# A change to a kernel

A Trainium2 kernel in Tile. Each change is traced through the code before it is run; then its result is given, and at the end why.

## The inputs

From the reference program:

~~~python
D_MODEL = 1024
BATCH = 1
SEQ = 512
DEPTH = 1
MEM_LEN = 256
EPS = 1e-6
NEG_INF = -1e30
BIG = 1e30
NSA_HEADS = 16
NSA_GROUPS = 4
NSA_HPG = NSA_HEADS // NSA_GROUPS
NSA_DH = 64
NSA_SCALE = NSA_DH ** -0.5
CMP_BLOCK = 32
CMP_STRIDE = 16
CMP_HIDDEN = 128
SEL_BLOCK = 64
SEL_TOPK = 16
N_LOCAL_FORCED = 2
WINDOW = 512
SEL_QBLOCK = 32
WIN_QBLOCK = 128
ML_HEADS = 4
ML_DH = 128
ML_CHUNK = 64
CONV_WIDTH = 4
MEM_HEADS = 4
MEM_DH = 128
MEM_SCALE = MEM_DH ** -0.5
D_FF = -(-8 * D_MODEL // (3 * 256)) * 256
N_BRANCH = 3
NSA_Q = NSA_HEADS * NSA_DH
NSA_KV = NSA_GROUPS * NSA_DH
ML_W = ML_HEADS * ML_DH
MEM_W = MEM_HEADS * MEM_DH
IN_SPLITS = (NSA_Q, 6 * NSA_KV, 3 * NSA_HEADS, 3 * ML_W, 2 * ML_HEADS, ML_W, MEM_W, N_BRANCH * D_MODEL)
IN_WIDTH = NSA_Q + 6 * NSA_KV + 3 * NSA_HEADS + 3 * ML_W + 2 * ML_HEADS + ML_W + MEM_W + N_BRANCH * D_MODEL
DEPTH_2 = 2
N_MIXERS = 2
POOL_WINDOWS = (2, 4, 8, 16)
N_POOL_GROUPS = len(POOL_WINDOWS)
CONV_KERNEL = 31
LN_EPS = 1e-5
def setup_inputs(seed=0):
    out = dict(first_inputs(seed))
    for name, value in second_inputs(seed + 1).items():
        if name != "x":
            out[name + "_2"] = value
    return out
def setup_inputs(seed=0):
    import zlib
    import numpy as np
    out = dict(_drawn_inputs(seed))
    spreads = {}
    factors = {'cmp_pe_k': 64.0,
     'ml_conv_b': 16.502,
     'g_mem': 4.814,
     'pool_b_2': 5.307,
     'conv_b_pw1_2': 8.0,
     'conv_b_dw_2': 4.986,
     'conv_ln_g_2': 3.067,
     'conv_ln_b_2': 8.0,
     'conv_b_pw2_2': 5.831,
     'cmp_w1_k': 3.752,
     'cmp_w2_k': 3.827,
     'cmp_pe_v': 8.0,
     'ml_head_g': 7.723}
    for name, (base, spread) in spreads.items():
        noise = np.random.default_rng([zlib.crc32(name.encode()), seed]).standard_normal(out[name].shape)
        drawn = base * np.exp(spread * noise) if base else spread * noise
        out[name] = __import__('jax').numpy.asarray(drawn.astype(out[name].dtype))
    for name, factor in factors.items():
        out[name] = (out[name] * factor).astype(out[name].dtype)
    return out
~~~

## The kernel

This version passes the check below. Parts that the changes do not touch are left out, as marked.

~~~python
from contextlib import ExitStack
import concourse.bass as bass
import concourse.tile as tile
from concourse import mybir
from concourse._compat import with_exitstack
from concourse.masks import make_identity
F32 = mybir.dt.float32
F32R = mybir.dt.float32r
BF16 = mybir.dt.bfloat16
AF = mybir.ActivationFunctionType
OP = mybir.AluOpType
AX = mybir.AxisListType
PSUM = bass.MemoryType.PSUM
P = 128
S = 512
D = 1024
KD = 8
NF = 22
NEG = -1.0e30
EPS = 1e-6
LN_EPS = 1e-5
ML_SC = 128.0 ** -0.5
TOK = {None: slice(0, 512), 0: slice(0, 256), 1: slice(256, 512)}
_VECS = [
    ("g_pre_mix", 8), ("g_mem", 8), ("g_post_mix", 8), ("g_pre_ffn", 8), ("g_post_ffn", 8),
    ("norm_g", 48), ("pool_b", 8), ("pool_scale", 8), ("b_pw1", 16), ("w_dw", 248), ("b_dw", 8),
# ... lines 27 to 35 left out
class WUnit:
    def __init__(self, src, kt, n, use, raw=False):
        self.src, self.kt, self.n, self.use, self.raw = src, kt, n, use, raw
class Group:
    def __init__(self, units):
        self.units = units
class Halves:
    def __init__(self, units, ahead, lag, turn=False):
        self.units, self.ahead, self.lag, self.turn = units, ahead, lag, turn
class Mix:
    def __init__(self, units, gen, n, drain=False):
        self.units, self.gen, self.n, self.drain = [u for u in units if u is not None], gen, n, drain
class Side:
    def __init__(self, gen, n=None):
        self.gen, self.n = gen, n
class Emit:
    RAW_AHEAD = 5
    SPLIT_AHEAD = 3
    BUFS = 5
    def __init__(self, nc, stage):
        self.nc, self.stage = nc, stage
        self.raw, self.sp = {}, {}
        self.units = []
        self.dma_i = self.split_i = 0
        self.deferred, self.lows = [], []
        self.lag = 0
    def _dma(self, i):
        u = self.units[i]
        pool, n = (self.early, 2) if u.raw else (self.stage, 3)
        t = pool.tile([P, KD, P], F32, tag="raw", name="raw", bufs=n)
        flat = t.rearrange("p k n -> p (k n)")
        src = u.src if isinstance(u.src, list) else [u.src]
        n = u.kt * u.n // len(src)
        for j, s in enumerate(src):
            self.nc.sync.dma_start(out=flat[:, j * n:(j + 1) * n], in_=s)
        self.raw[i] = flat[:, 0:u.kt * u.n]
    def _split(self, i):
        u = self.units[i]
# ... lines 74 to 81 left out
        fn = lambda: self.nc.vector.tensor_tensor(out=lo[:, 0:n], in0=r, in1=hi[:, 0:n].bitcast(F32), op=OP.subtract)
        if self.lag:
            self.lows.append([i, self.lag, fn])
# ... lines 85 to 90 left out
    def add(self, items):
        self.units = []
        for it in items:
            for u in it.units if isinstance(it, Mix) else [it]:
                self.units += u.units if isinstance(u, (Group, Halves)) else [u] if isinstance(u, WUnit) else []
        self.items = items
    def advance(self, i, ahead):
        while self.split_i < min(i + 1 + ahead, len(self.units)):
# ... lines 99 to 103 left out
        while self.dma_i < min(i + 1 + self.RAW_AHEAD, len(self.units)):
            self._dma(self.dma_i)
            self.dma_i += 1
    def prefetch(self, n):
        while self.dma_i < min(n, len(self.units)):
            self._dma(self.dma_i)
            self.dma_i += 1
    def defer(self, n, fn):
        self.deferred.append([n, fn])
# ... lines 113 to 129 left out
    def halves(self, u):
        at, ops = self.cur, []
        for i in range(len(u.units)):
# ... lines 133 to 136 left out
        lag, self.lag = self.lag, u.lag
        last = self.cur - 1
        for hf in range(2):
            self.advance(last, u.ahead[hf])
            gens = [v.use(*o, hf) for v, o in zip(u.units, ops)]
            i = 0
            while any(gens):
                g = gens[i]
                if g is not None:
# ... lines 146 to 151 left out
                    except StopIteration:
                        gens[i] = None
                        if hf:
                            self.advance(last, u.ahead[2 + i])
                i = (i + 1) % len(gens)
        self.lag = lag
    def steps(self, units):
        for u in units:
            if isinstance(u, Halves):
                yield from self.halves(u)
                continue
            gens = []
            for i, v in enumerate(u.units if isinstance(u, Group) else [u]):
                self.advance(self.cur, 0 if i else self.SPLIT_AHEAD)
# ... lines 166 to 178 left out
    def pull(gen, n):
        k = 0
        while n is None or k < n:
# ... lines 182 to 186 left out
    def run(self):
        self.cur = 0
        for it in self.items:
            if isinstance(it, (WUnit, Group, Halves)):
                self.pull(self.steps([it]), None)
            elif isinstance(it, Mix):
                total = sum(u.kt for u in it.units)
                done = at = 0
                for _ in self.steps(it.units):
                    at += 1
                    want = at * it.n // total
# ... lines 198 to 201 left out
            elif isinstance(it, Side):
                self.pull(it.gen, it.n)
            else:
                it()
        self.flush()
class Ring:
    def __init__(self, slots):
        self.slots, self.i = slots, 0
    def tile(self, shape, dtype, tag, name):
        pool, tag = self.slots[self.i % len(self.slots)]
# ... lines 212 to 219 stand in the diff
        t = M.np.tile([P, 4], F32, tag="ty", name="warm", bufs=2)
        M.nc.scalar.activation(out=t[:, 0:1], in_=M.eps_t, func=AF.Abs_reciprocal_sqrt)
    def early(self, hf, n):
        M = self.M
        def f():
            self.ps[hf] = M.psm.tile([P, S], F32, tag="mm", name="ps_tn")
            M.tok_sums(self.ps[hf], 0, [M.acc[0]], last=False, tiles=(2 * hf, 2 * hf + 1))
        M.em.defer(n, f)
    def close(self, hf, n):
        M = self.M
# ... lines 230 to 245 stand in the diff
            t = M.fp.tile([P, S], F32, tag="ft", name="ft", bufs=2)[:, cs]
            x = M.x[m][:, cs]
            nc.vector.scalar_tensor_tensor(out=t, in0=self.y[m][:, cs], scalar=M.vec(self.g, m),
                                           in1=self.ps[hf][:, 0:S // 2], op0=OP.mult, op1=OP.mult)
            (nc.gpsimd if m % 2 else nc.vector).tensor_tensor(out=x, in0=x, in1=t, op=OP.add)
            nc.scalar.activation(out=M.xh[m][:, cs], in_=x, func=AF.Identity, scale=M.vec(self.g_next, m))
        if m > 1:
            nc.vector.scalar_tensor_tensor(out=M.xl[m - 2][:, cs], in0=M.x[m - 2][:, cs],
                                           scalar=M.vec(self.g_next, m - 2), in1=M.xh[m - 2][:, cs].bitcast(F32),
                                           op0=OP.mult, op1=OP.subtract)
class Model:
    def __init__(self, ctx, tc, a, out):
        self.ctx, self.tc, self.nc, self.a, self.out = ctx, tc, tc.nc, a, out
        self.base = ctx.enter_context(tc.tile_pool(name="base", bufs=1))
        self.stage = ctx.enter_context(tc.tile_pool(name="stage", bufs=1))
        self.em = Emit(self.nc, self.stage)
        self.xh = [None] * KD
        self.xl = [None] * KD
        self.mqk, self.qm, self.qs, self.sg, self.so, self.sqk = {}, {}, {}, {}, {}, {}
        self.y = [None] * KD
        self.o = [None, None]
        self.ps_tn = None
# ... lines 268 to 276 left out
    def proj(self, out, hi, lo, xh, xl, k0=0, start=True, stop=True, cs=slice(None)):
# ... lines 278 to 282 left out
    def split(self, hi, lo, src, scale=None):
        nc = self.nc
        if scale is None:
            nc.scalar.copy(hi, src)
            nc.vector.tensor_tensor(out=lo, in0=src, in1=hi.bitcast(F32), op=OP.subtract)
        else:
            nc.scalar.activation(out=hi, in_=src, func=AF.Copy if isinstance(scale, float) else AF.Identity,
                                 scale=scale)
            nc.vector.scalar_tensor_tensor(out=lo, in0=src, scalar=scale, in1=hi.bitcast(F32),
                                           op0=OP.mult, op1=OP.subtract)
    def xslot(self, k):
# ... lines 294 to 300 stand in the diff
            nc.scalar.activation(out=self.acc[0], in_=src, func=AF.Square)
        else:
# ... lines 303 to 309 stand in the diff
        for _ in self.newton_steps(*a):
            pass
    def newton_steps(self, R, y, v, add, mul):
        nc = self.nc
        nc.vector.scalar_tensor_tensor(out=R, in0=v, scalar=add, in1=y, op0=OP.add, op1=OP.mult)
        yield
        nc.vector.scalar_tensor_tensor(out=R, in0=R, scalar=-0.5 * mul, in1=y, op0=OP.mult, op1=OP.mult)
        yield
        nc.vector.scalar_tensor_tensor(out=R, in0=R, scalar=1.5, in1=y, op0=OP.add, op1=OP.mult)
        yield
    def rsqrt(self, R, ps, n, dim, eps):
        y = self.np.tile([P, S], F32, tag="rs", name="ry", bufs=1)[:, 0:n]
        self.nc.scalar.activation(out=y, in_=ps, func=AF.Abs_reciprocal_sqrt, scale=1.0 / dim,
                                  bias=self.eps_t if eps == EPS else self.lneps_t)
        self.newton(R[:, 0:n], y, ps, dim * eps, 1.0 / dim)
    def rstd(self, acc, n=S, eps=EPS, dim=D, out=None, ps=None):
        acc = acc if isinstance(acc, list) else [acc]
        ps = self.psm.tile([P, S], F32, tag="mm", name="ps_n") if ps is None else ps
        for i, t in enumerate(acc):
            self.mm(ps[:, 0:n], self.ones, t, i == 0, i == len(acc) - 1)
        R = out if out is not None else self.np.tile([P, S], F32, tag="R", name="R", bufs=2)
        self.rsqrt(R, ps[:, 0:n], n, dim, eps)
        return R
    def norm_tile(self, m, x, g, gi, acc=True):
        hi, lo = self.xslot(m)
        self.split(hi, lo, x, self.vec(g, gi))
        if acc:
            self.sq_acc(x, m)
    def set_R(self):
        nc = self.nc
        nc.vector.tensor_tensor(out=self.acc[0], in0=self.acc[0], in1=self.acc[1], op=OP.add)
        self.R = self.rstd(self.acc[0])
    def tok_sums(self, ps, c, srcs, first=True, last=True, tiles=(0, 1, 2, 3)):
        for j, t in enumerate(srcs):
# ... lines 344 to 357 stand in the diff
        self.tok_sums(self.ps_tn, 0, [self.acc[0]], last=False)
        t = self.np.tile([P, 4], F32, tag="ty", name="warm", bufs=2)
        self.nc.scalar.activation(out=t[:, 0:1], in_=self.eps_t, func=AF.Abs_reciprocal_sqrt)
    def tok_rstd(self):
        if self.ps_tn is None:
            self.tok_start()
        self.tok_sums(self.ps_tn, 0, self.acc[1:], first=False)
        R = self.tok_rsqrt(self.ps_tn[:, 0:4], EPS, D)
        self.ps_tn = None
        return R
    def spread(self, R, ps=None):
        ps = self.psm.tile([P, S], F32, tag="mm", name="ps_r") if ps is None else ps
# ... lines 370 to 376 stand in the diff
        def f_units(f):
            def gate(hi, lo, hf=None):
                if not hf:
                    st["g", f] = self.pmm.tile([P, S], F32, tag="mm", name="ps_g")
                cs = TOK[hf]
                yield from self.proj(st["g", f][:, cs], hi, lo, self.xh, self.xl, cs=cs)
            def up(hi, lo, hf=None):
                if not hf:
                    st["u", f] = self.pmm.tile([P, S], F32, tag="mm", name="ps_u")
                ps, cs = st["u", f], TOK[hf]
# ... lines 387 to 389 left out
                if "R" in st:
                    act(ps)
                else:
                    late.append(lambda: act(ps))
            def act(ps):
                t = self.fp.tile([P, S], F32, tag="ft", name="ft", bufs=2)
                nc.vector.tensor_tensor(out=t, in0=st.pop(("g", f)), in1=self.R, op=OP.mult)
# ... lines 397 to 399 left out
                nc.vector.tensor_tensor(out=u, in0=ps, in1=self.R, op=OP.mult)
# ... lines 401 to 405 left out
            return [WUnit(win[2 * f], KD, P, gate), WUnit(win[2 * f + 1], KD, P, up)]
        def d_units(half):
            items = []
            f0 = half * 11
            for mp in range(4):
                for kp, (k0, k1) in enumerate(((0, 6), (6, 11))):
                    for m in (2 * mp, 2 * mp + 1):
                        def use(hi, lo, m=m, kp=kp, k0=k0):
                            if kp == 0:
                                st[m] = self.pmm.tile([P, S], F32, tag="mm", name="ps_d")
                            yield from self.proj(st[m], hi, lo, hh[f0:f0 + 11], hl[f0:f0 + 11], k0=k0,
                                      start=kp == 0, stop=kp == 1)
                            if kp == 1:
                                evict(half, m, st.pop(m))
                        items.append(WUnit(wdn[half, m][:, k0 * P:k1 * P], k1 - k0, P, use))
            if after and half:
                items[12:] = [Halves(last_units(), (2, 2, 3, 3, 3), 4)]
            return items
        def last_units():
            ms = (KD - 2, KD - 1)
            def part(hi, lo, hf, m, k0, k1):
                cs = TOK[hf]
                if m == ms[1] and hf == k0 == 0:
                    after.warm()
                if k0 == 0:
                    st["d", m, hf] = self.pmm.tile([P, S], F32, tag="mm", name="ps_d")[:, 0:S // 2]
                yield from self.proj(st["d", m, hf], hi, lo, hh[11:], hl[11:], k0=k0, start=k0 == 0, stop=k1 == 11, cs=cs)
                if k1 == 11:
                    evict(1, m, st.pop(("d", m, hf)), hf)
            def rest(hi, lo, hf):
                after.early(hf, (8, 12)[hf])
                for i, m in enumerate(ms):
                    yield from part(hi[:, 3 * i:3 * i + 3], lo[:, 3 * i:3 * i + 3], hf, m, 8, 11)
                after.close(hf, (4, 8)[hf])
            us = [WUnit(wdn[1, m][:, 0:8 * P], 8, P, lambda hi, lo, hf, m=m: part(hi, lo, hf, m, 0, 8)) for m in ms]
            return us + [WUnit([wdn[1, m][:, 8 * P:] for m in ms], 6, P, rest)]
        def norm():
            self.set_R()
            st["R"] = self.R
# ... lines 445 to 457 stand in the diff
                                           op0=OP.mult, op1=OP.add)
            if half == 1:
                if g is None:
# ... lines 461 to 473 stand in the diff
                ps = self.pmm.tile([P, S], F32, tag="mm", name="ps_o")
                cs = TOK[hf]
                n = cs.stop - cs.start
# ... lines 477 to 499 stand in the diff
                y[m] = self.fp.tile([P, S], F32, tag=f"dw{m}", name="yo")
# ... lines 501 to 508 stand in the diff
        def z_unit(g):
            def use(hi, lo):
                zp[g] = [self.pmm.tile([P, 2, 256], F32, tag="mm", name="ps_z") for _ in range(2)]
                for i in range(4):
                    for k in range(2):
                        cs = slice(i * P, (i + 1) * P)
                        self.mm3(zp[g][i // 2][:, i % 2, :], self.xh[2 * g + k][:, cs], self.xl[2 * g + k][:, cs],
                                 hi[:, k, :], lo[:, k, :], k == 0, k == 1)
                    yield
            return WUnit(a["poolw"][g], 2, 256, use)
        def prep():
            st["R"] = self.tok_rstd()
            st["sc"] = self.fp.tile([P, KD], F32, name="psc")
            st["bs"] = self.fp.tile([P, KD], F32, name="pbs")
            o = VOFF["pool_scale"]
            for g in range(4):
                nc.vector.tensor_scalar(out=st["sc"][:, 2 * g:2 * g + 2],
# ... lines 526 to 529 left out
        def z_evict(g):
            for b in range(2):
# ... lines 532 to 534 left out
                for t in range(2):
                    nc.scalar.activation(out=zh[:, t, :], in_=zp[g][b][:, t, :], func=AF.Identity,
                                         scale=st["R"][:, 2 * b + t:2 * b + t + 1])
                for t in range(2):
                    nc.vector.scalar_tensor_tensor(out=zl[:, t, :], in0=zp[g][b][:, t, :],
                                                   scalar=st["R"][:, 2 * b + t:2 * b + t + 1],
                                                   in1=zh[:, t, :].bitcast(F32), op0=OP.mult, op1=OP.subtract)
        def window(g):
# ... lines 543 to 546 left out
            for m in ms:
                ps[m] = self.pmm.tile([P, S], F32, tag="mm", name="ps_p")
                cs = slice((m % 2) * P, (m % 2) * P + P)
# ... lines 550 to 559 left out
            for m in ms:
                nc.vector.tensor_tensor(out=ps[m][:, 0:w // 2], in0=ps[m][:, 0:w // 2], in1=self.edge[:, g, 0:w // 2],
                                        op=OP.mult)
                if w > 2:
                    es = slice(S - (w // 2 - 1), S)
                    nc.vector.tensor_tensor(out=ps[m][:, es], in0=ps[m][:, es], in1=self.edge[:, g, 8:8 + w // 2 - 1],
                                            op=OP.mult)
            for m in ms:
                nc.vector.scalar_tensor_tensor(out=self.x[m], in0=ps[m], scalar=st["sc"][:, m:m + 1], in1=self.x[m],
                                               op0=OP.mult, op1=OP.add)
                hi, _ = self.xslot(m)
                nc.scalar.activation(out=hi, in_=self.x[m], func=AF.Identity, scale=self.vec(g_next, gi_next + m))
            for m in ms:
                nc.vector.scalar_tensor_tensor(out=self.xl[m], in0=self.x[m], scalar=self.vec(g_next, gi_next + m),
                                               in1=self.xh[m].bitcast(F32), op0=OP.mult, op1=OP.subtract)
# ... lines 575 to 586 stand in the diff
            bw = self.fp.tile([P, S], F32R, tag=f"dw{g}", name="bw")
            bn = self.fp.tile([P, 288], F32R, tag=f"dw{4 + g}", name="bn")
            self.nc.gpsimd.dma_start(out=bw, in_=self.a["band"][g][:, 0:S])
            self.nc.gpsimd.dma_start(out=bn, in_=self.a["band"][g][:, S:])
            self.band.append((bw, bn))
    def wide(self, tag, dt):
        return self.fp.tile([P, 544], dt, tag=tag, name=tag, bufs=13)
    def conv_items(self, g_next, gi_next):
        nc, a = self.nc, self.a
        PAD = 15
        W = S + 2 * PAD
        st, dw = {}, [None] * KD
        def a_use(hi, lo):
            st["a"] = self.pmm.tile([P, S], F32, tag="mm", name="ps_a")
            yield from self.proj(st["a"], hi, lo, self.xh, self.xl)
        def g_use(hi, lo, m):
            ps = self.pmm.tile([P, S], F32, tag="mm", name="ps_b")
            yield from self.proj(ps, hi, lo, self.xh, self.xl)
            t = self.fp.tile([P, S], F32, tag="ft", name="ft", bufs=2)
            nc.vector.tensor_tensor(out=t, in0=ps, in1=self.R, op=OP.mult)
# ... lines 607 to 609 left out
            nc.vector.tensor_tensor(out=u, in0=st["a"], in1=self.R, op=OP.mult)
# ... lines 611 to 619 left out
        def taps(m, n_pe):
# ... lines 621 to 627 left out
            pt = self.pmm.tile([P, S], F32, tag="mm", name="ps_t")
# ... lines 629 to 650 left out
        def finish(m):
# ... lines 652 to 654 left out
            if m == 0:
                st["d0"] = self.fp.tile([P, S], F32R, tag="fh", name="d0", bufs=2)
                nc.scalar.copy(st["d0"], d)
                pk = self.pmm.tile([P, S], F32, tag="mm", name="ps_k")
                self.mm(pk, self.mean_r, st["d0"], True, True)
                nc.vector.tensor_tensor(out=d, in0=pk, in1=d, op=OP.add)
            self.sq_acc(d, m)
# ... lines 662 to 674 left out
        def ln():
            ps = self.psm.tile([P, S], F32, tag="mm", name="ps_m")
            self.tok_sums(ps, 0, [st["mu"]], last=False)
            self.tok_sums(ps, 4, [self.acc[0]], first=False, last=False)
            finish(KD - 1)
            self.tok_sums(ps, 0, [dw[KD - 1]], first=False, last=False)
            self.tok_sums(ps, 4, [self.acc[1]], first=False)
            mv = self.fp.tile([P, 4], F32, name="ln_mu")
            va = self.fp.tile([P, 4], F32, name="ln_va")
            nc.vector.tensor_scalar(out=mv, in0=ps[:, 0:4], scalar1=1.0 / D, scalar2=None, op0=OP.mult)
# ... lines 685 to 687 left out
            mu = self.spread(mv)
            rs = self.spread(self.tok_rsqrt(va, LN_EPS, D))
# ... lines 690 to 709 left out
        def done(ps, m):
            nc.vector.scalar_tensor_tensor(out=self.x[m], in0=ps, scalar=self.vec("b_pw2", m), in1=self.x[m],
                                           op0=OP.add, op1=OP.add)
            self.norm_tile(m, self.x[m], g_next, gi_next + m)
        items = [prep]
# ... lines 715 to 718 left out
        for m in range(KD):
            pair = [WUnit(a["pw1"][2 * m], KD, P, a_use),
                    WUnit(a["pw1"][2 * m + 1], KD, P, lambda hi, lo, m=m: g_use(hi, lo, m))]
            if m == 0:
                items += [lambda: self.em.defer(12, self.set_R), Group(pair)]
# ... lines 724 to 728 left out
        for m in range(KD):
            def use(hi, lo, m=m):
                ps = self.pmm.tile([P, S], F32, tag="mm", name="ps_c")
                yield from self.proj(ps, hi, lo, [st["h", k] for k in range(KD)], [st["l", k] for k in range(KD)])
                self.em.defer(1, lambda: done(ps, m)) if m < KD - 1 else done(ps, m)
            pw2.append(WUnit(a["pw2"][m], KD, P, use))
        return items + [Group(pw2[0:3])] + pw2[3:]
    def final_tile(self, m):
        nc = self.nc
        if m == KD - 1:
            self.sq_acc(self.x[m], m)
        t = self.fp.tile([P, S], F32, tag="ft", name="ft", bufs=2)
        nc.scalar.activation(out=t, in_=self.x[m], func=AF.Identity, scale=self.vec("final_g", m))
        if m < KD - 1:
            self.sq_acc(self.x[m], m)
        def turn():
            ps = self.pmm.tile([P, 4, P], F32, tag="mm", name="ps_f")
# ... lines 746 to 754 left out
        if m < KD - 1:
            self.em.defer(4, turn)
        else:
            self.turn = turn
        if m == KD - 2:
            self.em.defer(5, self.tok_start)
    def final_items(self):
        nc = self.nc
        def fin():
            self.em.flush()
            R = self.tok_rstd()
            self.turn()
            for i in range(4):
                r = R[:, i:i + 1]
# ... lines 769 to 783 left out
        for hf in range(2):
            nc.sync.dma_start(out=self.mt[:, 4 * hf:4 * hf + 4, :],
                              in_=a["memT"][hf * 512:(hf + 1) * 512, :].rearrange("(k p) n -> p k n", p=P))
    def mem_prep(self):
# ... lines 788 to 790 left out
        sq = [None] * 4
        for k in range(KD):
# ... lines 793 to 795 left out
            if k % 2:
                i = k // 2
                sq[i] = self.mp.tile([P, 2, 256], F32, tag=f"a{4 + i}", name="msq")
                nc.scalar.activation(out=sq[i], in_=mt[:, 2 * i:2 * i + 2, :], func=AF.Square)
                if i:
                    nc.vector.tensor_tensor(out=sq[0], in0=sq[0], in1=sq[i], op=OP.add)
        self.msq = sq[0]
    def mem_norm(self):
        self.Rm = self.t0.tile([P, 256], F32, name="Rm")
        self.rstd([self.msq[:, i, :] for i in range(2)], n=256, out=self.Rm,
                  ps=self.ppv.tile([P, S], F32, tag="pv", name="ps_n"))
# ... lines 807 to 811 left out
    def mem_units(self):
        nc, a = self.nc, self.a
        items = []
        for h in range(8):
            def use(hi, lo, h=h):
                ps = (self.pmm.tile([P, S], F32, tag="mm", name="ps_mk") if h % 5 < 2 else
                      self.psc.tile([P, S], F32, tag="sc", name="ps_mk"))
                yield from self.proj(ps[:, 0:256], hi, lo, self.mh, self.ml)
                self.em.defer(2, lambda: evict(ps, h))
            def evict(ps, h):
                t = self.t0.tile([P, 256], F32, tag="mt", name="mt", bufs=3)
                nc.vector.tensor_tensor(out=t, in0=ps[:, 0:256], in1=self.Rm, op=OP.mult)
                if h < 4:
                    self.em.defer(2, lambda: self.split(self.mk_h[:, h, :], self.mk_l[:, h, :], t))
                    return
                def turn(c=h - 4):
                    pt = self.ptr.tile([P, S], F32, tag="tr", name="ps_mv")
                    pv = pt[:, 0:256].rearrange("p (t n) -> p t n", t=2)
                    for i in range(2):
                        nc.tensor.transpose(pv[:, i, :], t[:, i * P:(i + 1) * P], self.ident)
                    cs = slice(c * P, (c + 1) * P)
                    self.split(self.mv_h[:, :, cs], self.mv_l[:, :, cs], pv)
                self.em.defer(10, turn)
# ... lines 835 to 841 left out
    def x_prep(self):
        nc, mp = self.nc, self.mp
        acc = mp.tile([P, S], F32, tag="a0", name="xsq")
        xg = [mp.tile([P, 4, S], F32, tag=t, name="xg") for t in ("bh", "bl")]
        for m in range(KD):
            self.xh[m] = xg[m // 4][:, m % 4, :]
            nc.scalar.activation(out=self.xh[m], in_=self.x0[m], func=AF.Identity, scale=self.vec("g_pre_mix", m))
            t = acc if m == 0 else mp.tile([P, S], F32, tag=f"a{1 + m % 3}", name="xsq")
            nc.scalar.activation(out=t, in_=self.x0[m], func=AF.Square)
            if m:
                nc.vector.tensor_tensor(out=acc, in0=acc, in1=t, op=OP.add)
        self.xsq = acc
    def x_norm(self):
        self.R = self.rstd(self.xsq, ps=self.ppv.tile([P, S], F32, tag="pv", name="ps_n"))
    def x_scale(self):
        nc = self.nc
        t = [None] * KD
        for m in range(KD + 2):
            if m < KD:
                t[m] = self.t0.tile([P, S], F32, tag="xn", name="xn", bufs=3)
                nc.vector.scalar_tensor_tensor(out=t[m], in0=self.x0[m], scalar=self.vec("g_pre_mix", m), in1=self.R,
# ... lines 863 to 870 left out
    def feat(self, idx, evict):
        def use(hi, lo):
            ps = self.pmm.tile([P, S], F32, tag="mm", name="ps_z")
            yield from self.proj(ps, hi, lo, self.xh, self.xl)
            self.em.defer(2, lambda: evict(ps))
        return WUnit(self.a["wz"][idx], KD, P, use)
    def tok(self, idx, evict, pool, src=None, raw=False):
        nc = self.nc
        def use(hi, lo):
            ps = self.pmm.tile([P, S], F32, tag="mm", name="ps_t")
# ... lines 881 to 887 left out
            if raw:
                nc.vector.tensor_tensor(out=z, in0=ps, in1=self.R, op=OP.mult)
            else:
                nc.scalar.copy(z, ps)
            def turn():
                pt = self.ptr.tile([P, 4, P], F32, tag="tr", name="ps_tt")
                for i in range(4):
                    nc.tensor.transpose(pt[:, i, :], z[:, i * P:(i + 1) * P], self.ident)
                evict(pt)
            self.em.defer(3, turn)
        return WUnit(self.a["wz"][idx] if src is None else src, KD, P, use, raw)
    def gates_evict(self, pv):
        nc, mp = self.nc, self.mp
        self.gsig = mp.tile([P, 4, 48], F32, name="gsig")
        nc.scalar.activation(out=self.gsig, in_=pv[:, :, 0:48], func=AF.Tanh, scale=0.5)
        nc.vector.tensor_scalar(out=self.gsig, in0=self.gsig, scalar1=0.5, scalar2=0.5, op0=OP.mult, op1=OP.add)
        self.gf = self.mkp.tile([P, 4, 8], F32, name="gf")
        nc.vector.tensor_tensor(out=self.gf, in0=pv[:, :, 48:56],
                                in1=self.gateb.unsqueeze(1).to_broadcast([P, 4, 8]), op=OP.add)
    def gates_log(self):
# ... lines 908 to 910 left out
        ab, e, z, z2, acc = sm("g_ab"), sm("g_e"), sm("g_z"), sm("g_z2"), sm("g_acc")
# ... lines 912 to 917 left out
        nc.vector.memset(acc, 1.0 / 19.0)
# ... lines 919 to 927 left out
        for n in (17, 15, 13, 11, 9, 7, 5, 3, 1):
            nc.vector.tensor_tensor(out=acc, in0=acc, in1=z2, op=OP.mult)
            yield
            nc.vector.tensor_scalar(out=acc, in0=acc, scalar1=1.0 / n, scalar2=None, op0=OP.add)
            yield
        nc.vector.tensor_tensor(out=acc, in0=acc, in1=z, op=OP.mult)
        nc.vector.tensor_scalar(out=lf, in0=f_, scalar1=0.0, scalar2=None, op0=OP.min)
        yield
        nc.vector.scalar_tensor_tensor(out=lf, in0=acc, scalar=-2.0, in1=lf, op0=OP.mult, op1=OP.add)
    def gates_side(self):
# ... lines 938 to 940 left out
        ps = self.psc.tile([P, S], F32, tag="sc", name="ps_gate")
# ... lines 942 to 954 left out
        pr = self.psc.tile([P, S], F32, tag="sc", name="ps_rows")
# ... lines 956 to 967 left out
        pm = self.psc.tile([P, S], F32, tag="sc", name="ps_mx")
# ... lines 969 to 986 left out
        for i in range(3):
            for t in range(i + 1, 4):
                src = wx[:, i, :] if t == i + 1 else self.wb[i, t - 1]
# ... lines 990 to 996 left out
        pr2 = self.psc.tile([P, S], F32, tag="sc", name="ps_rows2")
# ... lines 998 to 1024 left out
    def ml_qk_evict(self, ps, h, which):
# ... lines 1026 to 1040 left out
        def halves():
# ... lines 1042 to 1052 left out
        cs = slice(h * P, (h + 1) * P)
        self.split(self.vh[:, :, cs], self.vl[:, :, cs], pv)
    def ml_head(self, h):
# ... lines 1056 to 1058 left out
        da = self.psc.tile([P, S], F32, tag="sc", name="ps_da")
        dm = self.psc.tile([P, S], F32, tag="sc", name="ps_dm")
# ... lines 1061 to 1074 left out
        def halves(j):
# ... lines 1076 to 1083 left out
            pss = self.ptr.tile([P, S], F32, tag="tr", name="ps_s")
# ... lines 1085 to 1091 left out
        pe = self.psc.tile([P, S], F32, tag="sc", name="ps_nm")
# ... lines 1093 to 1096 left out
    def ml_head_b(self, h):
        nc, t1 = self.nc, self.t1
        sqh, sql, ex = self.sqk.pop(h)
        num = self.ppv.tile([P, S], F32, tag="pv", name="ps_num")
        den = self.psc.tile([P, S], F32, tag="sc", name="ps_den")
# ... lines 1102 to 1110 left out
        sq = t1.tile([P, S], F32, tag="msqn", name="msqn", bufs=1)
# ... lines 1112 to 1115 left out
        pq = self.psc.tile([P, S], F32, tag="sc", name="ps_ms")
# ... lines 1117 to 1128 left out
    def ml_final(self, hs):
        nc = self.nc
        for h in hs:
            v, ng = self.nv.pop(h)
            R = self.mp.tile([P, S], F32, tag=f"y{4 + h}", name="mfr")
# ... lines 1134 to 1154 left out
    def cmp_side(self):
        nc, a, t2 = self.nc, self.a, self.t2
        for kv in "kv":
            w1, w2 = self.w1[kv]
            o = VOFF["pe_" + kv]
            src = self.cmpA[kv].rearrange("p g (n b) -> p g n b", b=8)
# ... lines 1161 to 1166 left out
            ph = self.psc.tile([P, S], F32, tag="sc", name="ps_h")
# ... lines 1168 to 1180 left out
            po = self.psc.tile([P, S], F32, tag="sc", name="ps_kc")
# ... lines 1182 to 1197 left out
    def mem_pair(self, h0):
        nc, t2 = self.nc, self.t2
        sc = 128.0 ** -0.5
# ... lines 1201 to 1205 left out
            ps = self.psc.tile([P, 2, 256], F32, tag="sc", name="ps_ms")
# ... lines 1207 to 1234 left out
            pt = self.ptr.tile([P, 2, 256], F32, tag="tr", name="ps_mt")
# ... lines 1236 to 1249 left out
            po = self.ppv.tile([P, S], F32, tag="pv", name="ps_mo")
# ... lines 1251 to 1255 left out
        def halves(i):
# ... lines 1257 to 1292 left out
    def nsa_group(self, g):
# ... lines 1294 to 1297 left out
        def c_score():
            kc = self.kc[:, g].rearrange("p c n -> p (c n)")
            cs = t3.tile([P, S], F32, tag="cpf", name="cs")
            for i in range(0, 4, 2):
                pc = self.psc.tile([P, 2, 4, 64], F32, tag="sc", name="ps_c")
# ... lines 1303 to 1326 left out
        def c_turn():
            pt = self.ptr.tile([P, S], F32, tag="tr", name="ps_ct")
# ... lines 1329 to 1337 left out
        prob, ptile, acc = {}, {}, {}
        def score(n):
            j, b, i = steps[n]
            w = (i + 1) * P
            ps = self.psc.tile([P, S], F32, tag="sc", name="ps_sc")
            xs = slice(i * P, (i + 1) * P)
# ... lines 1344 to 1361 left out
        def recip(n):
            p, sm = prob[n]
            rc = t3.tile([P, 1], F32, tag="src", name="src", bufs=4)
# ... lines 1365 to 1373 left out
        def turn(n):
# ... lines 1375 to 1377 left out
            ps = self.ptr.tile([P, S], F32, tag="tr", name="ps_tr")
# ... lines 1379 to 1381 left out
        def evict(n):
# ... lines 1383 to 1389 left out
            cs_ = slice((i % 2) * P, (i % 2) * P + P)
# ... lines 1391 to 1395 left out
        def pv(j, b, hf):
            th, tl = ptile.pop((j, b, hf))
            if b == 0 and hf == 0:
                acc[j] = self.ppv.tile([P, S], F32, tag="pv", name="ps_pv")
            o = acc[j]
            if b == 1 and hf == 0:
                rs = slice(32 * j, 32 * j + 32)
# ... lines 1403 to 1406 left out
            for s in range(n_s):
                c0 = P if s == n_s - 1 else 0
                v = self.vs[:, 2 * s + b].rearrange("p c d -> p (c d)")
                for pt in (th, tl):
                    self.mm(o[:, hf * 256 + c0:hf * 256 + 256], v, pt[:, s, c0:],
                            pt is th and b == hf == s == 0, pt is tl and b == 1 and hf == 1 and s == n_s - 1)
            if b == 1 and hf == 1:
                r = slice(64 * (j % 2), 64 * (j % 2) + 64)
# ... lines 1415 to 1417 left out
                late.append((n + EV[0], lambda: nc.scalar.copy(y[r], o[64:128])))
                late.append((n + EV[1], lambda: nc.vector.tensor_tensor(out=y[r], in0=o[0:64], in1=y[r], op=OP.add)))
                late.append((n + EV[2], lambda: self.split(yh[t][r], yl[t][r], y[r])))
        N = len(steps)
        late = []
        EV = (1, 1, 2)
        stages = ((score, 0), (turn, 4), (recip, 3), (rowmax, 1), (scale, 3), (evict, 5), (low, 5), (expo, 2))
        for n in range(N + 6):
            for f, lag in stages:
                if 0 <= n - lag < N:
                    f(n - lag)
            if n in extra:
                extra[n]()
            if n >= 6 and steps[n - 6][2] % 2 == 1:
                j, b, i = steps[n - 6]
                pv(j, b, i // 2)
            for d in [d for d in late if d[0] <= n]:
                late.remove(d)
                d[1]()
            yield
        for d in late:
            d[1]()
    def sig_unit(self, b, m, store):
        def evict(ps):
            self.sg[m] = store(m)
            self.nc.scalar.activation(out=self.sg[m], in_=ps, func=AF.Tanh, scale=0.5)
        return self.feat(40 + 8 * b + m, evict)
    def proj_unit(self, name, idx, m, hl, first, last=False):
        nc = self.nc
        def use(hi, lo):
            ps = self.pmm.tile([P, S], F32, tag="mm", name="ps_pj")
            yield from self.proj(ps, hi, lo, *hl())
            self.em.defer(2, lambda: done(ps))
        def done(ps):
# ... lines 1452 to 1458 left out
            if last:
                self.em.defer(3, lambda: self.split(*self.xslot(m), self.y[m], 0.5))
        return WUnit(self.a[name][idx], 4, P, use)
    def merge_items(self, b, name, hl, first, store, batch):
        items = []
# ... lines 1464 to 1468 left out
    def consts(self):
# ... lines 1470 to 1475 left out
        nc.vector.memset(self.eps_t, EPS)
# ... lines 1477 to 1512 left out
    def mix_items(self):
        a, tc = self.a, self.tc
        pools = {}
        def opn(name, attr, **kw):
            def f():
                p = tc.tile_pool(name=name, **kw)
                setattr(self, attr, p.__enter__())
# ... lines 1520 to 1525 left out
        def both():
            a, b = self.x_scale(), self.gates_log()
            while a or b:
                a = a if a and next(a, 0) is None else None
# ... lines 1530 to 1532 left out
                for _ in range(3):
                    b = b if b and next(b, 0) is None else None
                    yield
            while b and next(b, 0) is None:
                yield
        lag = lambda n: lambda: setattr(self.em, "lag", n)
        items = [lag(3)]
        RX, RM, XS = 13, 4, 10
        def head():
            for at, n in (("ppv", 1), ("psc", 3), ("ptr", 2), ("pmm", 2)):
                opn(at, at, bufs=n, space=PSUM)()
# ... lines 1544 to 1546 left out
            self.np = self.em.early = self.t0
            self.x0 = [None] * KD
            self.x_load(range(0, 1))
            self.em.prefetch(1)
            self.x_load(range(1, 4))
            self.em.prefetch(2)
            self.x_load(range(4, KD))
            self.em.prefetch(3)
            self.mem_load()
            self.em.prefetch(5)
# ... lines 1557 to 1561 left out
        vml = [self.tok(h, lambda pv, h=h: self.vml_evict(pv, h), "t0" if h < 2 else "t1") for h in range(4)]
        items += [head, lambda: self.em.defer(RX, self.x_norm),
                  Group([self.tok(None, self.gates_evict, "t0", src=a["wzg"], raw=True),
                         self.tok(0, lambda pv: self.vml_evict(pv, 0), "t0", raw=True)]), self.ml_consts,
                  lambda: self.em.defer(RM, self.mem_norm), Mix(mem, both(), XS + 27, True)] + vml[1:2]
        items += [self.em.flush, cls("t0"), opn("t1", "t1", bufs=1), self.ml_tri, lag(0)]
# ... lines 1568 to 1582 left out
        items += [self.em.flush, cls("t1"), opn("t2", "t2", bufs=1), self.cmp_alloc]
# ... lines 1584 to 1601 left out
        items += [self.em.flush, cls("t2"), cls("mkp"), opn("t3", "t3", bufs=1)]
# ... lines 1603 to 1621 left out
        items += [self.em.flush, cls("t3"), cls("mp")]
        def rings():
            self.psm = Ring([(self.ppv, "pv"), (self.psc, "sc")])
            self.pmm = Ring([(self.psc, "sc")] * 2 + [(self.ptr, "tr")] * 2 + [(self.pmm, "mm")] * 2)
        items += [rings]
        self.psum_close = [cls(n) for n in ("pmm", "ptr", "psc", "ppv")]
        return [it for it in items if it is not None]
    def open8(self):
        self.pmm = self.psm = self.ctx.enter_context(self.tc.tile_pool(name="pmm8", bufs=8, space=PSUM))
# ... lines 1631 to 1663 left out
        return self.t3.tile([P, S], F32, tag=f"z{m}", name="z")
    def build(self, part):
        tc, a = self.tc, self.a
        def later():
            self.fp = self.ctx.enter_context(tc.tile_pool(name="fp", bufs=1))
            self.np = self.fp
            self.x = [self.fp.tile([P, S], F32, tag=f"x{m}", name="x") for m in range(KD)]
            for m in range(KD):
                self.nc.scalar.dma_start(out=self.x[m], in_=a["xT"][m * P:(m + 1) * P, :])
        def dump(src):
            def f():
# ... lines 1675 to 1680 stand in the diff
        else:
            items = self.mix_items()
            if part == "y":
                items = items[:-3] + [dump(lambda m: self.y[m])] + items[-3:]
            else:
                items += [later] + self.out_items()
                if part == "mix":
                    items += [dump(lambda m: self.x[m])]
                else:
                    items += self.ffn1()
# ... lines 1691 to 1697 stand in the diff
            items += self.conv_items("norm_g", 40)
            items += self.ffn2(1, 1, None, 0)
            items += self.final_items()
            if part is None:
                items += self.psum_close
        self.em.add(items)
        self.em.run()
@with_exitstack
def tile_kernel(ctx, tc, a, out, part=None):
    ctx.enter_context(tc.manual_schedule())
    M = Model(ctx, tc, a, out)
    M.consts()
    M.build(part)
def _pack(inp):
# ... lines 1712 to 1753 left out
    o["f1in"] = gate_up(f("w_ffn_in")[0])
    o["f1dn"] = down(f("w_ffn_down")[0])
    o["f2in"] = np.stack([gate_up(fi[i, j]) for i in range(2) for j in range(2)])
    o["f2dn"] = np.stack([down(fo[i, j]) for i in range(2) for j in range(2)])
# ... lines 1758 to 1769 left out
    o["pw1"] = np.stack([cols(w1[:, :D]), cols(w1[:, D:])], 1).reshape(16, P, KD * P)
    o["pw2"] = cols(f("conv_w_pw2_2")[0])
    v = {
        "g_pre_mix": f("g_pre_mix"), "g_mem": f("g_mem"), "g_post_mix": f("g_post_mix"),
        "g_pre_ffn": f("g_pre_ffn"), "g_post_ffn": f("g_post_ffn"), "norm_g": f("norm_g_2"),
# ... lines 1775 to 1782 left out
def kernel(**inputs):
# ... lines 1784 to 1791 left out
    out = nc.dram_tensor("out_0_dram", (S, D), F32, kind="ExternalOutput").ap()
# ... lines 1793 to 1796 left out
~~~

## The check

Each version is built for the chip and then run in the instruction-level simulator with its race detector on. The run must end, and the outputs must be finite and agree with the reference within bounds. A version can fail by a data race, a semaphore race, a deadlock, NaN or inf, wrong values, a read of memory that it has not written, or a refusal by the build. The simulator fills memory that was never written with NaN and refuses most reads of bytes that still belong to an earlier tile. Tile gives a tile its slot at its first write; tiles of one tag take their slots in the order in which the code first writes them, while other ready work may be reordered; a deadlock over slots is found when the kernel is built. The race detector takes semaphore waits and drains, with what follows from them, as order. Queue order serves between TensorE's matmuls and transposes, except in the row-tile case below; on another engine it does not order a compute instruction's write after an earlier compute instruction's read, whatever the distance. It also counts as data races, when nothing orders them, two engines on one PSUM bank and 32-partition quadrant, reads included; two matmuls from different row tiles of one tiling mode into one bank and quadrant; and two Pool instructions in which different Q7 cores both read or both write the same 16 partitions, the cores being counted from each operand's start partition. A wait on an engine's compute instruction covers its earlier compute instructions. Most reads of SBUF or PSUM bytes last written under another tensor's name are refused, padding included.

## Change 1, to the kernel above

~~~diff
--- before.py
+++ after.py
@@ -212,8 +212,8 @@
         self.i += 1
         return pool.tile(shape, dtype, tag=tag, name=name)
 class PostNorm:
-    def __init__(self, M, y, g, g_next, second):
-        self.M, self.y, self.g, self.g_next, self.second = M, y, g, g_next, second
+    def __init__(self, M, y, g, g_next, second, sq):
+        self.M, self.y, self.g, self.g_next, self.second, self.sq = M, y, g, g_next, second, sq
         self.ps = [None, None]
     def warm(self):
         M = self.M
@@ -230,16 +230,21 @@
         last = M.acc[1]
         def sums():
             M.tok_sums(self.ps[hf], 0, [last], first=False, tiles=(2 * hf, 2 * hf + 1))
-            self.R = M.tok_rsqrt(self.ps[hf][:, 0:2], EPS, D)
+            self.root = M.tok_rsqrt(self.ps[hf][:, 0:2], EPS, D, True)
+        def newton():
+            self.R = self.root()
         def spread():
             self.ps[hf] = M.spread(self.R, self.ps[hf][:, S // 2:])
         M.em.defer(n, sums)
-        M.em.defer(n + 5, spread)
-        at = self.second if hf else n + 6
+        late = 2 if hf else 1
+        M.em.defer(n + late, newton)
+        M.em.defer(n + late + 4, spread)
+        at = self.second if hf else n + late + 4
         for m in range(KD + 2):
             M.em.defer(at + m * 3, lambda m=m: self.tile(hf, m))
         if hf:
-            M.em.defer(at + 28, M.squares)
+            for m in range(KD):
+                M.em.defer(self.sq + m, lambda m=m: M.sq_acc(M.x[m], m))
     def tile(self, hf, m):
         M, nc, cs = self.M, self.M.nc, TOK[hf]
         if m < KD:
@@ -294,7 +299,7 @@
         self.xh[k] = self.base.tile([P, S], F32R, tag=f"xh{k}", name=f"xh{k}")
         self.xl[k] = self.base.tile([P, S], F32R, tag=f"xl{k}", name=f"xl{k}")
         return self.xh[k], self.xl[k]
-    def sq_acc(self, src, m, cs=slice(0, S)):
+    def sq_acc(self, src, m, cs=slice(0, S), lag=0):
         nc = self.nc
         if m == 0:
             self.acc = [self.np.tile([P, S], F32, tag="acc", name="acc", bufs=2), None]
@@ -303,7 +308,12 @@
             t = self.np.tile([P, S], F32, tag="sq", name="sq", bufs=2)
             nc.scalar.activation(out=t[:, cs], in_=src, func=AF.Square)
             if m < KD - 1:
-                nc.vector.tensor_tensor(out=self.acc[0][:, cs], in0=self.acc[0][:, cs], in1=t[:, cs], op=OP.add)
+                acc = self.acc[0][:, cs]
+                add = lambda: nc.vector.tensor_tensor(out=acc, in0=acc, in1=t[:, cs], op=OP.add)
+                if lag:
+                    self.em.defer(lag, add)
+                else:
+                    add()
             else:
                 self.acc[1] = t
     def newton(self, *a):
@@ -344,14 +354,16 @@
             for n, i in enumerate(tiles):
                 self.mm(ps[:, c + n:c + n + 1], t[:, i * P:(i + 1) * P], self.ones[:, 0:1], first and j == n == 0,
                         last and j == len(srcs) - 1 and i == tiles[-1])
-    def tok_rsqrt(self, v, eps, dim):
+    def tok_rsqrt(self, v, eps, dim, later=False):
         n = v.shape[1]
         y = self.np.tile([P, 4], F32, tag="ty", name="ty", bufs=2)[:, 0:n]
         R = self.np.tile([P, 4], F32, tag="tR", name="tR", bufs=2)[:, 0:n]
         self.nc.scalar.activation(out=y, in_=v, func=AF.Abs_reciprocal_sqrt, scale=1.0 / dim,
                                   bias=self.eps_t if eps == EPS else self.lneps_t)
-        self.newton(R, y, v, dim * eps, 1.0 / dim)
-        return R
+        def root():
+            self.newton(R, y, v, dim * eps, 1.0 / dim)
+            return R
+        return root if later else root()
     def tok_start(self, pool=None):
         self.ps_tn = pool.tile([P, S], F32, tag="sc", name="ps_tn") if pool else \
             self.psm.tile([P, S], F32, tag="mm", name="ps_tn")
@@ -370,7 +382,7 @@
         for i in range(R.shape[1]):
             self.mm(ps[:, i * P:(i + 1) * P], R[:, i:i + 1].to_broadcast([P, P]), self.ident, True, True)
         return ps
-    def ffn_items(self, win, wdn, evict, r_at, at=None, after=None, halves=False):
+    def ffn_items(self, win, wdn, evict, r_at, at=None, after=None, halves=False, mid=None):
         nc = self.nc
         st, late = {}, []
         hh, hl = [None] * NF, [None] * NF
@@ -445,13 +457,13 @@
             for fn in late:
                 fn()
         us = [u for f in range(12) for u in f_units(f)]
-        items = [lambda: self.em.defer(r_at, norm), Halves(us[0:3], (0, 1, 1, 1, 2), 14, True) if halves else Group(us[0:3])] + us[3:4] + ([at] if at else []) + us[4:]
-        items += d_units(0)
+        items = [lambda: self.em.defer(r_at, norm), Halves(us[0:3], (0, 1, 1, 1, 1), 20, True) if halves else Group(us[0:3])] + us[3:4] + ([at] if at else []) + us[4:]
+        items += ([mid] if mid else []) + d_units(0)
         for f in range(12, NF):
             items += f_units(f)
         items += d_units(1)
         return items
-    def ffn2(self, i, j, g, gi, r_at=18, at=None, halves=False):
+    def ffn2(self, i, j, g, gi, r_at=18, at=None, halves=False, mid=None):
         nc = self.nc
         def evict(half, m, ps):
             nc.vector.scalar_tensor_tensor(out=self.x[m], in0=ps, scalar=0.5, in1=self.x[m],
@@ -461,13 +473,10 @@
                     self.final_tile(m)
                 else:
                     self.norm_tile(m, self.x[m], g, gi + m)
-        return self.ffn_items(self.a["f2in"][2 * i + j], self.a["f2dn"][2 * i + j], evict, r_at, at, halves=halves)
-    def squares(self):
-        for m in range(KD):
-            self.sq_acc(self.x[m], m)
+        return self.ffn_items(self.a["f2in"][2 * i + j], self.a["f2dn"][2 * i + j], evict, r_at, at, halves=halves, mid=mid)
     def out_items(self):
         y = [None] * KD
-        after = PostNorm(self, y, "g_post_mix", "g_pre_ffn", 20)
+        after = PostNorm(self, y, "g_post_mix", "g_pre_ffn", 17, 49)
         units = []
         for m in range(KD):
             def use(hi, lo, hf=None, m=m):
@@ -477,23 +486,24 @@
                 if m == KD - 2 and hf == 0:
                     after.warm()
                 if m == KD - 1:
-                    after.early(hf, 4)
+                    after.early(hf, 7 if hf else 4)
                 yield from self.proj(ps[:, 0:n], hi, lo, self.xh, self.xl, cs=cs)
                 if not hf:
                     y[m] = self.fp.tile([P, S], F32, tag=f"dw{m}", name="yo")
                 if hf is None:
                     self.nc.vector.tensor_copy(y[m], ps)
-                self.sq_acc(ps[:, 0:n], m, cs)
+                self.sq_acc(ps[:, 0:n], m, cs, 3 if hf else 0)
                 if hf is not None:
                     self.nc.scalar.copy(y[m][:, cs], ps[:, 0:n])
                 if m == KD - 1:
                     after.close(hf, 3)
             units.append(WUnit(self.a["wo"][m], KD, P, use))
-        return [Group(units[0:3])] + units[3:6] + [Halves(units[6:], (3, 3, 3, 3), 4)]
+        ahead = lambda n: lambda: setattr(self.em, "SPLIT_AHEAD", n)
+        return [Group(units[0:3])] + units[3:5] + [ahead(4), units[5], ahead(3), Halves(units[6:], (3, 3, 3, 3), 4)]
     def ffn1(self):
         nc = self.nc
         y = [None] * KD
-        after = PostNorm(self, y, "g_post_ffn", "norm_g", 15)
+        after = PostNorm(self, y, "g_post_ffn", "norm_g", 15, 49)
         def evict(half, m, ps, hf=None):
             cs = TOK[hf]
             if half == 0:
@@ -501,8 +511,8 @@
                 nc.scalar.copy(y[m], ps)
             else:
                 nc.vector.tensor_tensor(out=y[m][:, cs], in0=y[m][:, cs], in1=ps, op=OP.add)
-                self.sq_acc(y[m][:, cs], m, cs)
-        return self.ffn_items(self.a["f1in"], self.a["f1dn"], evict, 67, after=after, halves=True)
+                self.sq_acc(y[m][:, cs], m, cs, 3 if hf else 0)
+        return self.ffn_items(self.a["f1in"], self.a["f1dn"], evict, 64, after=after, halves=True)
     def pool_items(self, g_next, gi_next):
         nc, a = self.nc, self.a
         st, zp, zt = {}, {}, {}
@@ -575,12 +585,15 @@
         def bias(ms):
             for m in ms:
                 nc.scalar.activation(out=self.x[m], in_=self.x[m], func=AF.Identity, bias=st["bs"][:, m:m + 1])
+        def squares():
+            for m in range(KD):
+                self.sq_acc(self.x[m], m)
         bi = lambda *ms: lambda: bias(ms)
         ev = lambda g: lambda: z_evict(g)
         wn = lambda g: lambda: window(g)
         u = [z_unit(g) for g in range(4)]
         return [u[0], u[1], prep, u[2], ev(0), ev(1), u[3], bi(0, 1), wn(0), ev(2), bi(2, 3), wn(1), ev(3), bi(4, 5), wn(2), bi(6, 7), wn(3),
-                lambda: self.em.defer(9, self.squares)]
+                lambda: self.em.defer(9, squares)]
     def load_band(self):
         self.band = []
         for g in range(4):
@@ -1675,6 +1688,10 @@
                 for m in range(KD):
                     self.nc.sync.dma_start(out=self.out[m * P:(m + 1) * P, :], in_=src(m))
             return f
+        def rings8():
+            if part is None:
+                self.pmm = self.psm = Ring([(self.psc, "sc")] * 3 + [(self.ptr, "tr")] * 2 + [(self.pmm.slots[-1][0], "mm")] * 2
+                                           + [(self.ppv, "pv")])
         items = []
         if part == "b2":
             items += [later, self.open8, lambda: [self.norm_tile(m, self.x[m], "norm_g", m) for m in range(KD)]]
@@ -1691,7 +1708,7 @@
                     if part == "b1":
                         items += [dump(lambda m: self.x[m])]
         if part in (None, "b2"):
-            items += self.ffn2(0, 0, "norm_g", 8, 67, self.load_band, True)
+            items += self.ffn2(0, 0, "norm_g", 8, 64, self.load_band, True, rings8)
             items += self.pool_items("norm_g", 16)
             items += self.ffn2(0, 1, "norm_g", 24, 18)
             items += self.ffn2(1, 0, "norm_g", 32)
~~~

### Trace

1. Hunks in order.
- `PostNorm.__init__` takes `sq`.
- `close` splits the root into `self.root` (at n) and `newton` (n+2 or n+1), with `spread` 4 later. Hf 0 tiles start at n+5, and squares run one per step from `self.sq`.
- `sq_acc` gets `lag`, which defers the add (tags acc, sq).
- `tok_rsqrt` gets `later` (tags ty, tR).
- `ffn_items` and `ffn2` get `mid`. The Halves tuple becomes (0,1,1,1,1) with lag 20, and `squares` leaves Model.
- `out_items`: second 17, sq 49, early 7 in half 1, lag 3, SPLIT_AHEAD 4 for one unit.
- `ffn1`: sq 49, lag 3, r_at 64.
- `pool_items`: local `squares`.
- `build`: `rings8` makes one ring of eight PSUM slots, and ffn2(0,0) gets r_at 64 and `mid`.

2. Does the deferred add arrive before its sum? Mix's total counts `u.kt`, so a unit is taken to yield 8 times. In `out_items` half 1, unit 6 ends and queues its add at 3. Unit 7 then queues early at 7, which reads `[M.acc[0]]`. 3 < 7, so the add is traced first. The old 4 would leave one step of margin. m = 7 makes no add, only `self.acc[1] = t`. `close` captures `last = M.acc[1]` after `sq_acc`, and its sums fire at 3 after the end, behind early (7 of 8). This rests on the two gens running one after the other when `turn` is false. The deciding lines 146-151 are left out, but an alternation would already have lost m = 6 from the early sum.

3. The same in `ffn1`. `rest` queues early at 12 in half 1. The m = 6 part takes 3 steps (k 8..11), so its add lands at 6, and m = 7 ends at 6. `close(1, 8)` sums at 14. Order is add 6, early 12, sums 14. For hf 0 or None the lag is `3 if hf else 0` = 0, so first trips are unchanged. The lambda binds `acc`, `t` and `cs` locally, so a later rebinding of `self.acc` cannot divert it.

4. Sq slots, bufs=2. The half 1 sequence is t6, t7. The next sq tile comes from `sq_acc(x[1])` at 50, long after t6's add and t7's sums. No slot is wanted while its reader is still to be traced.

5. Root split. `root` closes over y, R and v = `self.ps[hf][:, 0:2]`. Hf 0 of out: sums 3, newton 4, spread 8. Spread writes `self.ps[hf][:, S // 2:]`, other columns of the same bank, after newton's reads of v are traced, so Tile orders vector against tensor there. Could half 1 overwrite `self.root` or `self.R` too soon? Half 1 lasts 16 steps (22 in ffn1) and its sums follow its close, so hf 0's spread at 8 is past. R is made by `tile()` before its first write, which takes the slot only then. Tags ty and tR hold two each: warm (ty only), hf 0, hf 1 in turn, each dead before its successor's successor.

6. For hf 0 `spread` and `tile(0, 0)` now both have n+5, where the old code had n+5 and n+6. `tile` reads `self.ps[hf][:, 0:S // 2]`, which means the broadcast only after spread has rebound `self.ps[hf]`. Spread is deferred earlier in `close`, so insertion order serves. The firing loop (lines 113-129) is left out. A list filled by `append` and walked forward gives the right order, and nothing printed reverses it. This remains a small open point.

7. Do the matmuls of the next stage meet written xh and xl? After out half 1 (16 steps from close(0)), ffn half 0 with turn taking reads k at about 16+3k. tile(0, m) writes xh[m] at 8+3m, and xl[k] comes with m = k+2, at 14+3k. k = 0: 14 before 16; k = 7: 35 before 37. Half 1 reads at 24+3k; xl is at 17+3(k+2) = 23+3k. Both moved earlier than the old 20, so staleness is less likely than before. hf 0 writes columns 0:256 while half 1 of wo reads 256:512 of the same tile, which is disjoint.

8. Squares and norm. x[7]'s second half is updated at 17+21 = 38 (36 in ffn1). Squares run at 49..56, in order m = 0..7, and `m == 0` makes the new acc. `norm` fires at 64, above 56, so `set_R` finds `acc[1]` set. ps_g/ps_u held before R: three half units take 48 steps, then units 3 and 4 reach 64. Five tiles stand, at most a sixth begins, and the old pmm ring has six positions. 64 eases this.

9. SPLIT_AHEAD 4 with BUFS 5. At unit 5, splits reach 9: units 5..9 are five buffers, and unit 4 has been traced to its end. The raw of 9 was requested by the previous advance (4+1+5 = 10, indices to 9). Then Halves with last = 7, ahead 3 splits to 10: 6..10, five again, unit 6 kept through both halves. ffn Halves holds 8, 9, 10 and, from half 1, 11: four. The tuple index `2 + i` goes to 4, and the tuple has five entries.

10. Lag 20. Unit 11's hi is split at the start of half 1, its lo 20 steps later, within 24, before unit 11 is used. Its raw slot stays occupied longer, so later weight DMAs on sync wait for a vector subtract. That subtract depends on no later DMA, so no cycle forms. The forcing code is left out, and the count does not need it.

11. `rings8`. Capacity: psc 3, ptr 2, pmm 2, ppv 1, equal to the repeats in the new ring. `self.pmm.slots[-1][0]` is read before the assignment and is the real pmm pool. It is called as an item between units, where deferred PostNorm work (end 42, squares 56, norm 64) lies over a hundred steps back. Leftover g/u tiles have their readers traced, so new tiles can wait on them.

12. Distances in the eight-ring. Pool, counted from z0: z0 = 0,1; z1 = 2,3; ps_tn = 4; z2 = 5,6; z3 = 7,8. Tile 8 takes 0's bank, and `ev(0), ev(1)` precede `u[3]`. window 0 = 9,10 takes 1 and 2, evicted. window 1 = 11,12 takes 3 and 4 (prep's root done). window 2 = 13,14 takes 5,6 after ev(2). window 3 = 15,16 takes 7,8 after ev(3). A mid-ring start only changes which pool is hit, every ring position still recurring after 8. In conv, ps_a, ps_b and ps_t are three per m. `ln` has ps_m, mu, rs, and then three ps_c: well under 8, though 690-709 are left out. Final: ps_d pairs, ps_f and ps_tn are short-lived.

13. Names. `self.squares` was used in `close` and in pool, and both are replaced. `Ring.tile` receives no `bufs` from psm or pmm callers shown. All new vector, scalar and tensor operands keep their old dtypes and memories. `psum_close` still closes the same four pools.

14. Weighing. No printed line yields a stale read, a slot cycle or an illegal operand. The riskiest new access is `tile(0, 0)` reading `self.ps[0]` in the same step as `spread`, covered by spread being appended first in `close`. Next is the acc read by early(1), covered by lag 3 against 7. The forecast is a pass.

Verdict before the run: it passes the check (chance of passing: 82 in 100).

### Result

The version passed the check. It also gave the right result on a Trainium2 chip.

## Why change 1 passed

A near version read memory that it had not written, or went out of bounds:

~~~text
RuntimeError: Attempt to read data for psum tensor ps_tn_10788 (id: 552) accessed memory that's potentially conflicting with
  - ps_n_8380 (line 213, id: 490)
~~~

From that version to this one:

~~~diff
--- before.py
+++ after.py
@@ -237,5 +237,5 @@
             self.ps[hf] = M.spread(self.R, self.ps[hf][:, S // 2:])
         M.em.defer(n, sums)
-        late = 3 if hf else 1
+        late = 2 if hf else 1
         M.em.defer(n + late, newton)
         M.em.defer(n + late + 4, spread)
@@ -504,5 +504,5 @@
         nc = self.nc
         y = [None] * KD
-        after = PostNorm(self, y, "g_post_ffn", "norm_g", 14, 49)
+        after = PostNorm(self, y, "g_post_ffn", "norm_g", 15, 49)
         def evict(half, m, ps, hf=None):
             cs = TOK[hf]
~~~

The place that separates the two versions is half 1 of `PostNorm.close` in `ffn1`. `after.close(hf, (4, 8)[hf])` gives n = 8. With `late = 2 if hf else 1`, the sums fire at 8, `newton` at 10 and `spread` at 8 + 2 + 4 = 14. The first `tile(1, 0)` fires at `self.second`, which is 15, so it is one step behind.

`tile` reads `self.ps[hf][:, 0:S // 2]`. That means the broadcast only after `spread` has rebound `self.ps[hf]` to its columns from `S // 2`. Before that, the name holds the whole `ps_tn` tile, in whose first half only the few columns of token sums are written.

The near version had `late` 3 and second 14. Its spread came at 8 + 3 + 4 = 15 and its first tile at 14, so that tile read 256 columns of `ps_tn` that mostly still belonged to an earlier tile. The message says this: a read of `ps_tn_10788` conflicts with `ps_n_8380`. It does not print the reading instruction; `tile(1, 0)` in `ffn1` is the likely one. `out_items` was safe either way: spread at 9 or 10 against 17. The rule comes from the code's step counts and the check's refusal of stale bytes.

The trace in hindsight. The forecast was right, but the deciding comparison was never made. Step 6 found the right hazard, a tile reading before the rebind, and tested it for hf 0 only. Steps 5 and 7 took up half 1 without setting ffn1's spread at 14 against its second of 15. Step 14 then named `tile(0, 0)` as the riskiest access.

Step 7 is false in "Both moved earlier than the old 20": only half 1 of `out_items` stood at 20; its hf 0 stood at n + 6 = 9 and is now at 8. Step 12's "three per m" for conv leaves out `ps_k`, a fourth PSUM tile that `finish` takes for m = 0.

Steps 2, 6, 10 and 12 leaned on left-out lines. The pass settles step 6's open point: spread at n + 5 does come before the hf 0 tile of the same count.

To carry over. When deferred work rebinds a buffer name that other deferred work reads, and one count is relative (`n + late + 4`) while the other is a constant (`second`), compute both counts for every caller and every half.
